# Down-projection weight streaming moved from the SP queue to the GpSimd queue, with separate semaphores for the first expert's load

A Trainium2 kernel in raw Bass, reviewed for correctness before it was run.

## The reference

~~~python
import jax
import jax.numpy as jnp
from jax import lax
import numpy as np
D_MODEL = 1024
BATCH = 1
SEQ = 256
DEPTH = 1
CHUNK = 64
D_MIX = D_MODEL
D_CONV = D_MIX // 2
D_LRU = D_MIX - D_CONV
CONV_GROUPS = 8
LRU_HEADS = 8
LRU_HEAD_DIM = D_LRU // LRU_HEADS
SHORT_CONV_WIDTH = 3
LRU_CONV_WIDTH = 4
LRU_C = 8.0
IN_COLS = 3 * D_CONV + 2 * D_LRU
N_EXPERTS = 32
TOP_K = 4
D_EXPERT = D_MODEL
SWIGLU_LIMIT = 7.0
SWIGLU_ALPHA = 1.702
EXPERT_BLOCK = 256
LN_EPS = 1e-5
DEEPNORM_ALPHA = (2.0 * DEPTH) ** 0.25
DEEPNORM_BETA = (8.0 * DEPTH) ** -0.25
kernel_name = "hybrid_conv_rglru_moe_deepnorm"
def _layer_norm(x, g, b):
    xf = x.astype(jnp.float32)
    mu = jnp.mean(xf, axis=-1, keepdims=True)
    var = jnp.mean(jnp.square(xf - mu), axis=-1, keepdims=True)
    return ((xf - mu) * lax.rsqrt(var + LN_EPS) * g.astype(jnp.float32) + b.astype(jnp.float32)).astype(x.dtype)
def _causal_depthwise_conv(u, w):
    k = w.shape[0]
    return lax.conv_general_dilated(
        u, w[:, None, :].astype(u.dtype), window_strides=(1,), padding=[(k - 1, 0)],
        dimension_numbers=('NWC', 'WIO', 'NWC'), feature_group_count=u.shape[-1])
def _linear_recurrence_combine(left, right):
    a_l, b_l = left
    a_r, b_r = right
    return a_l * a_r, a_r * b_l + b_r
def _rg_lru(u, w_r, b_r, w_i, b_i, lam):
    bsz, seq, width = u.shape
    uh = u.reshape(bsz, seq, LRU_HEADS, LRU_HEAD_DIM)
    r = jax.nn.sigmoid((jnp.einsum('bshi,hij->bshj', uh, w_r).reshape(bsz, seq, width) + b_r).astype(jnp.float32))
    i = jax.nn.sigmoid((jnp.einsum('bshi,hij->bshj', uh, w_i).reshape(bsz, seq, width) + b_i).astype(jnp.float32))
    log_a = -LRU_C * r * jax.nn.softplus(-lam.astype(jnp.float32))
    a = jnp.exp(log_a)
    b = jnp.sqrt(-jnp.expm1(2.0 * log_a)) * (i * u.astype(jnp.float32))
    _, h = lax.associative_scan(_linear_recurrence_combine, (a, b), axis=1)
    return h.astype(u.dtype)
def _mixer(x, w_in, conv_w, lru_conv_w, lru_conv_b, w_rgate, b_rgate, w_igate, b_igate, lru_lambda, w_out):
    proj = jnp.einsum('bsd,dc->bsc', x, w_in)
    c_b, c_c, c_h, r_x, r_g = jnp.split(
        proj, [D_CONV, 2 * D_CONV, 3 * D_CONV, 3 * D_CONV + D_LRU], axis=-1)
    y_conv = c_b * _causal_depthwise_conv(c_c * c_h, conv_w)
    u = _causal_depthwise_conv(r_x, lru_conv_w) + lru_conv_b
    y_lru = _rg_lru(u, w_rgate, b_rgate, w_igate, b_igate, lru_lambda) * jax.nn.gelu(r_g)
    mix = jnp.concatenate([y_conv, y_lru], axis=-1)
    return jnp.einsum('bsc,cd->bsd', mix, w_out)
def _moe(x, w_router, b_router, w_gu, b_gu, w_dn, b_dn):
    bsz, seq, d = x.shape
    n_tok = bsz * seq
    n_assign = n_tok * TOP_K
    n_blocks = -(-n_assign // EXPERT_BLOCK) + N_EXPERTS
    xt = x.reshape(n_tok, d)
    logits = (xt @ w_router + b_router).astype(jnp.float32)
    top_v, top_e = lax.top_k(logits, TOP_K)
    gates = jax.nn.softmax(top_v, axis=-1).astype(x.dtype)
    flat_e = top_e.reshape(-1)
    order = jnp.argsort(flat_e)
    e_sorted = flat_e[order]
    counts = jnp.bincount(flat_e, length=N_EXPERTS)
    padded = (counts + EXPERT_BLOCK - 1) // EXPERT_BLOCK * EXPERT_BLOCK
    pad_end = jnp.cumsum(padded)
    pad_start = pad_end - padded
    grp_start = jnp.cumsum(counts) - counts
    dest = pad_start[e_sorted] + jnp.arange(n_assign) - grp_start[e_sorted]
    x_pad = jnp.zeros((n_blocks * EXPERT_BLOCK, d), x.dtype).at[dest].set(xt[order // TOP_K])
    block_e = jnp.minimum(
        jnp.searchsorted(pad_end, jnp.arange(n_blocks) * EXPERT_BLOCK, side='right'), N_EXPERTS - 1)
    def expert_block(args):
        xb, e = args
        h = xb @ w_gu[e] + b_gu[e]
        h_glu = jnp.minimum(h[:, :D_EXPERT], SWIGLU_LIMIT)
        h_lin = jnp.clip(h[:, D_EXPERT:], -SWIGLU_LIMIT, SWIGLU_LIMIT)
        act = h_glu * jax.nn.sigmoid(SWIGLU_ALPHA * h_glu) * (h_lin + 1.0)
        return act @ w_dn[e] + b_dn[e]
    y_pad = lax.map(expert_block, (x_pad.reshape(n_blocks, EXPERT_BLOCK, d), block_e))
    y_pad = y_pad.reshape(n_blocks * EXPERT_BLOCK, d)
    slot = jnp.zeros((n_assign,), dest.dtype).at[order].set(dest)
    y = y_pad[slot].reshape(n_tok, TOP_K, d)
    return jnp.einsum('tkd,tk->td', y, gates).reshape(bsz, seq, d)
def setup_inputs(seed: int = 0) -> dict:
    key = jax.random.key(seed)
    ks = jax.random.split(key, 22)
    f32 = jnp.float32
    nrm = lambda k, shape, s: jax.random.normal(k, shape, f32) * s
    u = jax.random.uniform(ks[11], (DEPTH, D_LRU), f32, minval=0.9, maxval=0.999)
    s = u ** (1.0 / LRU_C)
    lru_lambda = jnp.log(s) - jnp.log1p(-s)
    return {
        "x": nrm(ks[0], (BATCH, SEQ, D_MODEL), 1.0),
        "w_in": nrm(ks[1], (DEPTH, D_MODEL, IN_COLS), D_MODEL ** -0.5),
        "conv_w": nrm(ks[2], (DEPTH, SHORT_CONV_WIDTH, D_CONV), SHORT_CONV_WIDTH ** -0.5),
        "lru_conv_w": nrm(ks[3], (DEPTH, LRU_CONV_WIDTH, D_LRU), LRU_CONV_WIDTH ** -0.5),
        "lru_conv_b": nrm(ks[4], (DEPTH, D_LRU), 0.01),
        "w_rgate": nrm(ks[5], (DEPTH, LRU_HEADS, LRU_HEAD_DIM, LRU_HEAD_DIM), LRU_HEAD_DIM ** -0.5),
        "b_rgate": nrm(ks[6], (DEPTH, D_LRU), 0.01),
        "w_igate": nrm(ks[7], (DEPTH, LRU_HEADS, LRU_HEAD_DIM, LRU_HEAD_DIM), LRU_HEAD_DIM ** -0.5),
        "b_igate": nrm(ks[8], (DEPTH, D_LRU), 0.01),
        "lru_lambda": lru_lambda,
        "w_out": nrm(ks[9], (DEPTH, D_MIX, D_MODEL), D_MIX ** -0.5 * DEEPNORM_BETA),
        "ln1_g": 1.0 + nrm(ks[10], (DEPTH, D_MODEL), 0.02),
        "ln1_b": nrm(ks[12], (DEPTH, D_MODEL), 0.02),
        "w_router": nrm(ks[13], (DEPTH, D_MODEL, N_EXPERTS), D_MODEL ** -0.5),
        "b_router": nrm(ks[14], (DEPTH, N_EXPERTS), 0.01),
        "w_gate_up": nrm(ks[15], (DEPTH, N_EXPERTS, D_MODEL, 2 * D_EXPERT), D_MODEL ** -0.5),
        "b_gate_up": nrm(ks[16], (DEPTH, N_EXPERTS, 2 * D_EXPERT), 0.01),
        "w_down": nrm(ks[17], (DEPTH, N_EXPERTS, D_EXPERT, D_MODEL), D_EXPERT ** -0.5 * DEEPNORM_BETA),
        "b_down": nrm(ks[18], (DEPTH, N_EXPERTS, D_MODEL), 0.01),
        "ln2_g": 1.0 + nrm(ks[19], (DEPTH, D_MODEL), 0.02),
        "ln2_b": nrm(ks[20], (DEPTH, D_MODEL), 0.02),
    }
def reference(x, w_in, conv_w, lru_conv_w, lru_conv_b, w_rgate, b_rgate, w_igate, b_igate, lru_lambda,
              w_out, ln1_g, ln1_b, w_router, b_router, w_gate_up, b_gate_up, w_down, b_down, ln2_g, ln2_b):
    for l in range(DEPTH):
        mixed = _mixer(x, w_in[l], conv_w[l], lru_conv_w[l], lru_conv_b[l], w_rgate[l], b_rgate[l],
                       w_igate[l], b_igate[l], lru_lambda[l], w_out[l])
        x = _layer_norm(DEEPNORM_ALPHA * x + mixed, ln1_g[l], ln1_b[l])
        ffn = _moe(x, w_router[l], b_router[l], w_gate_up[l], b_gate_up[l], w_down[l], b_down[l])
        x = _layer_norm(DEEPNORM_ALPHA * x + ffn, ln2_g[l], ln2_b[l])
    return x
_drawn_inputs = setup_inputs
def setup_inputs(seed=0):
    import zlib
    import numpy as np
    out = dict(_drawn_inputs(seed))
    spreads = {}
    factors = {'lru_conv_b': 3.111,
     'b_rgate': 64.0,
     'b_igate': 44.491,
     'b_router': 3.451,
     'b_gate_up': 8.0,
     'b_down': 8.0,
     'ln2_g': 8.054,
     'ln2_b': 8.37}
    for name, (base, spread) in spreads.items():
        noise = np.random.default_rng([zlib.crc32(name.encode()), seed]).standard_normal(out[name].shape)
        drawn = base * np.exp(spread * noise) if base else spread * noise
        out[name] = jnp.asarray(drawn.astype(out[name].dtype))
    for name, factor in factors.items():
        out[name] = (out[name] * factor).astype(out[name].dtype)
    return out
~~~

## The kernel before

This version passed the check below.

Parts that the change does not touch are left out, as marked.

~~~python
from contextlib import ExitStack
import concourse.bass as bass
from concourse import mybir
F32 = mybir.dt.float32
BF16 = mybir.dt.bfloat16
I32 = mybir.dt.int32
U32 = mybir.dt.uint32
ALU = mybir.AluOpType
ACT = mybir.ActivationFunctionType
AX = mybir.AxisListType
P = 128
SLOTS = 32
GROUPS = P // SLOTS
LRU_C = 8.0
SWIGLU_LIMIT = 7.0
SWIGLU_ALPHA = 1.702
LN_EPS = 1e-5
TOP_K = 4
GELU_IN = 2.0 * (2.0 / 3.141592653589793) ** 0.5
GELU_CUBE = 0.044715
TINY = 1e-35
NO_LOGIT = -3.0e38
TAKEN = 3.0e38
def trunk(nc, x, w_in, conv_w, lru_conv_w, lru_conv_b, w_rgate, b_rgate, w_igate, b_igate, lru_lambda, w_out,
          ln1_g, ln1_b, w_router, b_router, w_gate_up, b_gate_up, w_down, b_down, ln2_g, ln2_b, out):
    SEQ, D = x.shape[1], x.shape[2]
    KT = D // P
    TH = SEQ // P
    C = D // 2
    CT = C // P
    E = w_router.shape[2]
    F = w_down.shape[2]
    HD = w_rgate.shape[2]
    CW = conv_w.shape[1]
    LW = lru_conv_w.shape[1]
    alpha = (2.0 * x.shape[0]) ** 0.25
    assert (SEQ, D, E, F) == (256, 1024, 32, 1024) and 2 * HD == P
    QF = F // GROUPS
    MAXB = TOP_K * SEQ // SLOTS + E
    GC = 4
    DC = 2
    GK = KT // GC
    PIECE = 512
    RX, RG, CC, CH, CB = range(5)
    COLS = {RX: 3 * C, RG: 3 * C + C, CC: C, CH: 2 * C, CB: 0}
    with ExitStack() as ctx:
        def sb(name, shape, dt=F32):
            return ctx.enter_context(nc.sbuf_tensor(name, shape, dt))
        def sem(name):
            return ctx.enter_context(nc.semaphore(name))
        gu_buf = sb("gu_buf", [P, 2, KT, 2 * F])
        dn_buf = sb("dn_buf", [P, KT, D])
        xs = sb("xs", [P, TH, D])
        turned = sb("turned", [P, KT, SEQ])
# ... lines 55 to 58 left out
        stack_ident = sb("stack_ident", [P, E])
        slot_iota = sb("slot_iota", [P, GROUPS, SLOTS])
        slot_count = sb("slot_count", [P, SLOTS])
        before = sb("before", [P, P], BF16)
        ones_bf = sb("ones_bf", [P, P], BF16)
        block_base = sb("block_base", [P, MAXB + 1])
        part_iota = sb("part_iota", [P, 1])
        b_rout = sb("b_rout", [P, E])
        scaled_ident = sb("scaled_ident", [P, P])
        onehot = sb("onehot", [P, TH, GROUPS, SLOTS])
        gated = sb("gated", [P, TH, P])
        back = sb("back", [P, TH * P])
# ... lines 71 to 74 left out
        act_t = sb("act_t", [P, KT, SLOTS])
        bias_sel = sb("bias_sel", [P, GROUPS, SLOTS])
        places = sb("places", [P, TH, E])
        gates = sb("gates", [P, TH, E])
        small = sb("small", [P, 512])
        bounds = sb("bounds", [1, E + 1], I32)
        expert_of = sb("expert_of", [1, P], I32)
        w_piece = gu_buf[:, 1].rearrange("p (s a) (b n) -> p s (a b) n", s=4, n=PIECE)
        piece_slot = {RX: 0, RG: 1, CC: 2, CH: 3, CB: 0}
        w_out_v = gu_buf[:, 1, 2:6].rearrange("p a (b n) -> p (a b) n", n=D)
        scratch = dn_buf[:].rearrange("p q n -> p (q n)")
        at = [0]
        def take(n):
            at[0] += n
            return scratch[:, at[0] - n:at[0]]
        rx = take(CT * (SEQ + LW - 1)).rearrange("p (i t) -> p i t", i=CT)
        cv = take(CT * (SEQ + CW - 1)).rearrange("p (i t) -> p i t", i=CT)
# ... lines 92 to 100 left out
        turned_v = turned[:].rearrange("p k t -> p (k t)")
        mix_v = mix[:].rearrange("p k t -> p (k t)")
        y_sb = mix_v[:, 0:QF]
        b_dn = mix_v[:, QF:2 * QF]
        b_gu = turned_v[:, 0:2 * QF]
        gates_t = turned_v[:, 2 * QF:2 * QF + SEQ]
        dn_extra = [late[:, 0, :], late[:, 1, :], mix_v[:, D:2 * D], turned_v[:, D:2 * D]]
        ident_v = ident[:].rearrange("p (j e) -> p j e", j=GROUPS)
        sel_bf = bias_sel[:].rearrange("p j s -> p (j s)")[:, 0:E].bitcast(BF16).rearrange("p (h e) -> p h e", h=TH)
        prm = small[:, 0:64]
        N_PRM = CT * (LW + CW + 4)
        ln1_cols = prm[:, N_PRM:N_PRM + 2 * KT].rearrange("p (v k) -> p v k", v=2)
        off_lw, off_cw, off_lb, off_br, off_bi, off_lam = [CT * v for v in (0, LW, LW + CW, LW + CW + 1, LW + CW + 2, LW + CW + 3)]
        ps = ctx.enter_context(nc.psum_tensor("ps", [P, 8, 512], F32))
        HB, Y0, Y1, TB = 4, 5, 6, 7
        RB, YB = Y0, Y1
        def half(bank, n):
            return ps[:, bank, 256 * n:256 * n + 256]
        def mixed(h, c):
            return ps[:, 2 * h + c, :]
        def summed(h, c):
            return ps[:, 2 * c:2 * c + 2, QF * h:QF * (h + 1)]
        def like(v, tile):
            return tile.rearrange("p (a n) -> p a n", a=2) if len(v.shape) == 3 else tile
        S = {n: sem(n) for n in (
            "x_in0", "x_in1", "params_in", "matrices_in", "router_in", "wout_in0", "wout_in1", "ln1_in", "ln2_in", "bgu_in", "bdn_in", "extra_in", "stored",
            "ident_ok", "consts", "params_zero", "matrices_zero", "closed_zero",
            "params_ps", "params_ok", "xt_ps", "xt_act", "xt_dve", "proj", "rx_sb", "rg_sb", "cc_sb", "u_ok", "lam_ok", "lam_sig",
            "softplus_ok", "gates_ps", "gate_sb", "tanh_ok", "tanh_kept", "sqrt_ok", "gelu_in", "gelu_sig", "ch_used",
            "mix_lru", "mix_conv", "lru_out_ps", "out_ps",
            "wsum_in", "wsum_ps", "wr_ok", "v_ok", "var_ok", "centred", "rstd_ok", "x1_ok", "vt_ps", "vt_sb", "lpart_ps", "lpart_sb", "logits_ps", "top_ok", "exp_in", "exp_ok",
            "gates_ok", "gates_t_ps", "gates_t_ok", "sel_ok", "rank_ps", "closed_ok", "closed_ps", "bounds_ok",
            "onehot0", "rows0_ps",
            "rows_t_ok", "sel_bias", "h_ps", "onehot_ok", "y_sb", "back_sb", "rows_ps", "gated_ok", "back_ps", "act_ok",
            "act_t_sb", "y_ps", "glu_ok", "lin_ok", "scaled_ok", "sig_ok",
            "acc_done", "fin_var", "fin_centred", "fin_rstd", "fin_ok", "dve_link", "pool_link")}
        w_in_s = [sem(f"w_in{i}") for i in range(5)]
        rx_in = [sem(f"rx_in{i}") for i in range(3)]
        gu_in = [[sem(f"gu_in{b}{c}") for c in range(GC)] for b in range(2)]
        dn_in = [sem(f"dn_in{c}") for c in range(DC)]
        gu_used = [sem(f"gu_used{c}") for c in range(GC - 1)] + [S["h_ps"]]
        dn_used = [sem("dn_used0"), S["y_ps"]]
        gu_src = w_gate_up[0].rearrange("e (p k) n -> e p (k n)", p=P)
        dn_src = w_down[0].rearrange("e (p q) n -> e p (q n)", p=P)
        DK = KT // DC
        GRUN, DRUN = GK * 2 * F, DK * D
        def gu_chunk(b, c):
            return gu_buf[:, b, GK * c:GK * (c + 1), :].rearrange("p k n -> p (k n)")
        def dn_chunk(c):
            return dn_buf[:, DK * c:DK * (c + 1), :].rearrange("p q n -> p (q n)")
        w_in_src = w_in[0].rearrange("(k p) n -> p k n", p=P)
        w_out_src = w_out[0].rearrange("(k p) n -> p k n", p=P)
        x_src = x[0].rearrange("(h p) d -> p h d", p=P)
        out_dst = out[0].rearrange("(h p) d -> p h d", p=P)
        block = ctx.enter_context(nc.Block())
        @block.sync
        def _(sp):
            def load_gu(e, b, c):
                return sp.dma_start(gu_chunk(b, c), gu_src[e][:, GRUN * c:GRUN * (c + 1)]).then_inc(gu_in[b][c], 16)
            def load_dn(e, c):
                return sp.dma_start(dn_chunk(c), dn_src[e][:, DRUN * c:DRUN * (c + 1)]).then_inc(dn_in[c], 16)
            for h in range(TH):
                sp.dma_start(xs[:, h, :], x_src[:, h, :]).then_inc(S[f"x_in{h}"], 16)
            for k0, k1, landed in ((0, 2, rx_in[0]), (2, 4, rx_in[1]), (4, KT, rx_in[2])):
                sp.dma_start(w_piece[:, piece_slot[RX], k0:k1, :], w_in_src[:, k0:k1, COLS[RX]:COLS[RX] + PIECE]).then_inc(landed, 16)
            for i in (RG, CC, CH):
                sp.dma_start(w_piece[:, piece_slot[i]], w_in_src[:, :, COLS[i]:COLS[i] + PIECE]).then_inc(w_in_s[i], 16)
            sp.wait_ge(S["proj"], 1)
            sp.dma_start(w_piece[:, piece_slot[CB]], w_in_src[:, :, COLS[CB]:COLS[CB] + PIECE]).then_inc(w_in_s[CB], 16)
            for c in range(2):
                load_gu(0, 0, c)
            sp.wait_ge(S["proj"], 2)
            sp.dma_start(w_out_v[:, 0:CT], w_out_src[:, CT:KT]).then_inc(S["wout_in0"], 16)
            for c in range(2, GC):
                load_gu(0, 0, c)
            sp.wait_ge(S["proj"], 3)
            sp.dma_start(w_out_v[:, CT:KT], w_out_src[:, 0:CT]).then_inc(S["wout_in1"], 16)
            sp.wait_ge(S["gates_ps"], 2)
            sp.dma_start(late[:, 0, :], ln1_g[0:1, :].to_broadcast([P, D])).then_inc(S["ln1_in"], 16)
            sp.dma_start(late[:, 1, :], ln1_b[0:1, :].to_broadcast([P, D])).then_inc(S["ln1_in"], 16)
            sp.wait_ge(S["proj"], 4)
            load_gu(1, 1, 3)
            sp.wait_ge(S["proj"], 5)
            load_gu(1, 1, 0)
            bias_src = b_gate_up[0].rearrange("e (two j n) -> j e two n", two=2, j=GROUPS)
            for j in range(GROUPS):
                sp.dma_start(b_gu[E * j:E * (j + 1), :].rearrange("p (two n) -> p two n", two=2), bias_src[j]).then_inc(S["bgu_in"], 16)
            def load_extra(j):
                sp.dma_start(dn_extra[j], dn_src[1][:, D * j:D * (j + 1)]).then_inc(S["extra_in"], 16)
            load_extra(3)
            sp.wait_ge(S["mix_lru"], 1)
            sp.wait_ge(S["mix_conv"], 2)
            for c in range(DC):
                load_dn(0, c)
            sp.wait_ge(S["lru_out_ps"], 1)
            load_gu(1, 1, 1)
            sp.wait_ge(S["out_ps"], 2 * TH)
            load_gu(1, 1, 2)
            sp.wait_ge(S["lpart_ps"], TH)
            load_extra(2)
            for j in range(GROUPS):
                sp.dma_start(b_dn[E * j:E * (j + 1), :], b_down[0][:, QF * j:QF * (j + 1)]).then_inc(S["bdn_in"], 16)
            sp.wait_ge(S["centred"], 2 * TH)
            load_extra(0)
            sp.wait_ge(S["bounds_ok"], 1)
            def blocks_before(e):
                return sp.value_load(bounds[0:1, bass.ds(e, 1)], min_val=1, max_val=MAXB)
            def stream_gu(e, b, chunks=range(GC)):
                used = blocks_before(e - 1)
                for c in chunks:
                    sp.wait_ge(gu_used[c], used)
                    sp.dma_start(gu_chunk(b, c),
                                 gu_src[bass.ds(e, 1)].rearrange("o p r -> p (o r)")[:, GRUN * c:GRUN * (c + 1)]).then_inc(gu_in[b][c], 16)
            def stream_dn_chunk(e, c, used):
                sp.wait_ge(dn_used[c], used)
                sp.dma_start(dn_chunk(c), dn_src[bass.ds(e, 1)].rearrange("o p r -> p (o r)")[:, DRUN * c:DRUN * (c + 1)]).then_inc(dn_in[c], 16)
            def stream_dn(e):
                used = blocks_before(e)
                for c in range(DC):
                    stream_dn_chunk(e, c, used)
            stream_gu(2, 0, range(0, GC // 2))
            sp.wait_ge(S["x1_ok"], 2 * TH)
            load_extra(1)
            stream_gu(2, 0, range(GC // 2, GC))
            after_0 = blocks_before(1)
            stream_dn_chunk(1, 1, after_0)
            stream_dn_chunk(2, 0, after_0)
            stream_gu(3, 1, range(0, GC // 2))
            stream_dn_chunk(2, 1, blocks_before(2))
            stream_gu(3, 1, range(GC // 2, GC))
            with sp.Fori(2, E // 2) as pair:
                stream_dn(pair * 2 - 1)
                stream_gu(pair * 2, 0)
                stream_dn(pair * 2)
                stream_gu(pair * 2 + 1, 1)
            stream_dn(E - 1)
            sp.dma_start(late[:, 0, :], ln2_g[0:1, :].to_broadcast([P, D])).then_inc(S["ln2_in"], 16)
            sp.dma_start(late[:, 1, :], ln2_b[0:1, :].to_broadcast([P, D])).then_inc(S["ln2_in"], 16)
            for h in range(TH):
                for c in range(2):
                    sp.wait_ge(S["fin_ok"], 2 * h + c + 1)
                    sp.dma_start(out_dst[:, h, 512 * c:512 * c + 512], xs[:, h, 512 * c:512 * c + 512]).then_inc(S["stored"], 16)
            sp.wait_ge(S["stored"], 16 * 2 * TH)
        @block.gpsimd
        def _(pool):
            links = [0]
            def link(ins):
                links[0] += 1
                ins.then_inc(S["pool_link"], 1)
                pool.wait_ge(S["pool_link"], links[0])
            nc.gpsimd.memset(params_in, 0.0).then_inc(S["params_zero"], 1)
            link(nc.gpsimd.memset(ident[:], 0.0))
            nc.gpsimd.affine_select(out=ident[:], in_=ident[:], compare_op=ALU.not_equal, fill=1.0, base=0,
                                    pattern=[[-1, P]], channel_multiplier=1).then_inc(S["ident_ok"], 1)
            nc.gpsimd.memset(late[:, 0, 0:CT * P], 0.0).then_inc(S["matrices_zero"], 1)
            nc.gpsimd.memset(late[:, 1, 0:CT * P], 0.0).then_inc(S["matrices_zero"], 1)
            nc.gpsimd.iota(slot_iota[:], pattern=[[0, GROUPS], [1, SLOTS]], base=0, channel_multiplier=0,
                           allow_small_or_imprecise_dtypes=True)
            nc.gpsimd.iota(slot_count[:], pattern=[[1, SLOTS]], base=1, channel_multiplier=0,
                           allow_small_or_imprecise_dtypes=True)
            nc.gpsimd.iota(block_base[:], pattern=[[SLOTS, MAXB + 1]], base=0, channel_multiplier=0,
                           allow_small_or_imprecise_dtypes=True)
            nc.gpsimd.iota(part_iota[:], pattern=[[0, 1]], base=0, channel_multiplier=1,
                           allow_small_or_imprecise_dtypes=True)
            link(nc.gpsimd.memset(gated[:, 0, :], 1.0))
            link(nc.gpsimd.affine_select(out=gated[:, 1, :], in_=gated[:, 0, :], compare_op=ALU.is_gt, fill=0.0, base=0,
                                         pattern=[[1, P]], channel_multiplier=-1))
            nc.gpsimd.tensor_copy(before[:], gated[:, 1, :])
            nc.gpsimd.tensor_copy(ones_bf[:], gated[:, 0, :])
            pool.wait_ge(S["ident_ok"], 1)
            nc.gpsimd.tensor_scalar(scaled_ident[:], ident[:], alpha, None, ALU.mult)
            nc.gpsimd.memset(closed, 0.0).then_inc(S["closed_zero"], 1)
            nc.gpsimd.memset(small[:, 380:382], -0.5).then_inc(S["consts"], 1)
            for h in range(TH):
                pool.wait_ge(S["var_ok"], h + 1)
                nc.gpsimd.tensor_tensor(small[:, 374 + h:375 + h], small[:, 370 + h:371 + h], small[:, 380:381], ALU.pow).then_inc(S["rstd_ok"], 1)
            for h in range(TH):
                pool.wait_ge(S["fin_var"], h + 1)
                nc.gpsimd.tensor_tensor(small[:, 374 + h:375 + h], small[:, 370 + h:371 + h], small[:, 380:381], ALU.pow).then_inc(S["fin_rstd"], 1)
        @block.scalar
        def _(act):
            act.wait_ge(S["params_zero"], 1)
            row = 0
            for src, n in ((lru_conv_w[0].rearrange("k (i p) -> (k i) p", p=P), LW), (conv_w[0].rearrange("k (i p) -> (k i) p", p=P), CW),
                           (lru_conv_b[0].rearrange("(i p) -> i p", p=P), 1), (b_rgate[0].rearrange("(i p) -> i p", p=P), 1),
                           (b_igate[0].rearrange("(i p) -> i p", p=P), 1), (lru_lambda[0].rearrange("(i p) -> i p", p=P), 1),
                           (ln1_g[0].rearrange("(i p) -> i p", p=P), KT // CT), (ln1_b[0].rearrange("(i p) -> i p", p=P), KT // CT)):
                act.dma_start(params_in[row:row + n * CT, :], src).then_inc(S["params_in"], 16)
                row += n * CT
            for b in (0, 2):
                act.wait_ge(S["xt_ps"], b + 1)
                nc.scalar.copy(turned[:, 2 * b:2 * b + 2, :], ps[:, b, :].rearrange("p (k t) -> p k t", k=2)).then_inc(S["xt_act"], 1)
            act.wait_ge(S["matrices_zero"], 2)
            for dst, src in ((wr_bd, w_rgate), (wi_bd, w_igate)):
                heads = src[0].rearrange("(i two) r c -> two r i c", two=2)
                for s in range(2):
                    act.dma_start(dst[HD * s:HD * (s + 1), :, HD * s:HD * (s + 1)], heads[s]).then_inc(S["matrices_in"], 16)
            act.dma_start(wr[:], w_router[0].rearrange("(k p) e -> p k e", p=P)).then_inc(S["router_in"], 16)
            act.dma_start(b_rout[:], b_router[0:1, :].to_broadcast([P, E])).then_inc(S["router_in"], 16)
            act.wait_ge(S["lam_ok"], 1)
            nc.scalar.activation(small[:, 80:84], small[:, 76:80], ACT.Sigmoid).then_inc(S["lam_sig"], 1)
            act.wait_ge(S["proj"], 1)
            for b in range(2):
                nc.scalar.copy(rx[:, 2 * b:2 * b + 2, LW - 1:], ps[:, 4 + b, :].rearrange("p (i t) -> p i t", i=2)).then_inc(S["rx_sb"], 1)
            act.wait_ge(S["proj"], 2)
            for b in range(2):
                nc.scalar.copy(gel[:, 2 * b:2 * b + 2, :], ps[:, 6 + b, :].rearrange("p (i t) -> p i t", i=2)).then_inc(S["rg_sb"], 1)
            for n, (dst, off) in enumerate(((rgate, off_br), (igate, off_bi))):
                act.wait_ge(S["gates_ps"], n + 1)
                act.wait_ge(S["params_ok"], 1)
                for i in range(CT):
                    nc.scalar.activation(dst[:, i, :], half(4 + 2 * n + i // 2, i % 2), ACT.Sigmoid,
                                         bias=prm[:, off + i:off + i + 1]).then_inc(S["gate_sb"], 1)
            act.wait_ge(S["softplus_ok"], 1)
            act.wait_ge(S["gate_sb"], CT)
            for i in range(CT):
# ... lines 317 to 334 left out
            nc.scalar.copy(gates_t, half(TB, 0)).then_inc(S["gates_t_ok"], 1)
            act.wait_ge(S["bounds_ok"], 1)
            n_blocks = act.value_load(bounds[0:1, E:E + 1], min_val=1, max_val=MAXB)
            with act.Fori(0, n_blocks) as g:
                now = g + 1
                act.wait_ge(S["glu_ok"], now)
# ... lines 341 to 346 left out
        def _(dve):
            V = nc.vector
# ... lines 349 to 353 left out
            def in_blocks(v):
                return v.rearrange("p (a q) -> p q a", q=KT)
            V.memset(rx[:, :, 0:LW - 1], 0.0)
            V.memset(cv[:, :, 0:CW - 1], 0.0)
# ... lines 358 to 439 left out
            V.tensor_reduce(wsum[:, E:2 * E], folded.rearrange("p k e -> p e k"), AX.X, ALU.add).then_inc(S["wsum_in"], 1)
            final = small[:, 0:48].rearrange("p (h j s) -> p h j s", h=TH, j=GROUPS)
            stats = small[:, 336:360].rearrange("p (h c s) -> p h c s", h=TH, c=2)
            mv = small[:, 360:364].rearrange("p (h s) -> p h s", h=TH)
            def norm_stats(h, c):
                return V.bn_stats(stats[:, h, c, :], xs[:, h, 512 * c:512 * c + 512])
            def final_stats(h, j):
                return V.bn_stats(final[:, h, j, :], ps[:, j, QF * h:QF * (h + 1)])
            def norm_variance(h, from_stats, var_sem):
                link(V.bn_aggr(mv[:, h, :], from_stats[:, h, :, :]))
                V.tensor_scalar(small[:, 370 + h:371 + h], mv[:, h, 1:2], LN_EPS, None, ALU.add).then_inc(var_sem, 1)
            def centre(h, c, src, dst, gains, done):
                return V.scalar_tensor_tensor(dst, src, mv[:, h, 0:1], like(dst, gains[:, 512 * c:512 * c + 512]),
                                              ALU.subtract, ALU.mult).then_inc(done, 1)
            def scale(h, c, src, dst, biases, done):
                return V.scalar_tensor_tensor(dst, src, small[:, 374 + h:375 + h], like(src, biases[:, 512 * c:512 * c + 512]),
                                              ALU.mult, ALU.add).then_inc(done, 1)
            def residual(h, c):
# ... lines 458 to 460 left out
                dve.wait_ge(S["v_ok"], 2 * h + c + 1)
                return norm_stats(h, c)
            def scale_0(c):
                dve.wait_ge(S["centred"], c + 1)
# ... lines 465 to 484 left out
            def choose(h):
# ... lines 486 to 489 left out
                link(V.memset(top[:, h, TOP_K:], NO_LOGIT))
                return V.match_replace(taken[:, h, :], top[:, h, :], lgx[:, h, :], TAKEN)
            dve.wait_ge(S["ln1_in"], 32)
            residual(0, 0)
# ... lines 494 to 521 left out
            ins.then_inc(S["onehot0"], 1)
            V.tensor_copy(bias_sel[:], ident_v[:, :, 0:1].to_broadcast([P, GROUPS, SLOTS])).then_inc(S["sel_bias"], 1)
            dve.wait_ge(S["rows0_ps"], 1)
            V.transpose(rows_t[:], in_blocks(half(Y0, 0))).then_inc(S["rows_t_ok"], 1)
# ... lines 526 to 531 left out
            V.memset(zero, 0.0)
            V.memset(bounds[:, 0:1], 0)
            link(V.tensor_scalar(nb_s, nb_i, SLOTS.bit_length() - 1, None, ALU.logical_shift_right))
            link(V.tensor_copy(nb, nb_s))
            link(V.tensor_tensor_scan(ends, nb, zero, 0.0, ALU.add, ALU.add))
            V.tensor_copy(bounds[0:1, 1:E + 1], ends[0:1, :]).then_inc(S["bounds_ok"], 1)
            link(V.tensor_scalar(small[:, 96:128], ends, part_iota[:], None, ALU.is_le))
            dve.wait_ge(S["closed_zero"], 1)
# ... lines 540 to 554 left out
            def pick(base, column):
                for h in range(TH):
                    ins = V.tensor_scalar(onehot[:, h], slot_iota[:], base, column(h), ALU.add, ALU.is_equal)
                return ins
            n_blocks = dve.value_load(bounds[0:1, E:E + 1], min_val=1, max_val=MAXB)
            with dve.Fori(0, n_blocks) as g:
                now = g + 1
                e = dve.value_load(expert_of[0:1, bass.ds(g, 1)], min_val=0, max_val=E - 1)
                e_next = dve.value_load(expert_of[0:1, bass.ds(now, 1)], min_val=0, max_val=E - 1)
                for h in range(TH):
                    ins = V.tensor_scalar(gated[:, h, :], onehot[:, h].rearrange("p j s -> p (j s)"), gates[:, h, bass.ds(e, 1)], None, ALU.mult)
                ins.then_inc(S["gated_ok"], 1)
                dve.wait_ge(S["gated_ok"], now)
                pick(block_base[:, bass.ds(now, 1)], lambda h: places[:, h, bass.ds(e_next, 1)]).then_inc(S["onehot_ok"], 1)
                dve.wait_ge(S["h_ps"], now)
                V.tensor_scalar(glu[:], half(HB, 0), SWIGLU_LIMIT, None, ALU.min).then_inc(S["glu_ok"], 1)
# ... lines 571 to 579 left out
                V.transpose(rows_t[:], in_blocks(half(RB, 0))).then_inc(S["rows_t_ok"], 1)
                V.tensor_copy(bias_sel[:], ident_v[:, :, bass.ds(e_next, 1)].to_broadcast([P, GROUPS, SLOTS])).then_inc(S["sel_bias"], 1)
                dve.wait_ge(S["back_ps"], now)
            dve.wait_ge(S["ln2_in"], 32)
            dve.wait_ge(S["acc_done"], 1)
            for h in range(TH):
                for j in range(GROUPS):
                    ins = final_stats(h, j)
                link(ins)
# ... lines 589 to 600 left out
        def _(pe):
            T = nc.tensor
# ... lines 603 to 655 left out
            def mixer_out(n, h, c, k):
                return T.matmul(ps[:, 2 * h + c, :], mix[:, k, P * h:P * (h + 1)], w_out_v[:, n, 512 * c:512 * c + 512],
                                start=(n == 0), stop=(n == KT - 1))
            for n in range(CT):
# ... lines 660 to 683 left out
            def start_sum():
                for j in range(GROUPS):
                    for h in range(TH):
                        T.matmul(ps[:, j, QF * h:QF * (h + 1)], scaled_ident[:], xs[:, h, QF * j:QF * (j + 1)],
                                 start=(h == 0), stop=False, skip_group_check=True)
            per = KT // GROUPS
            def route_part(h):
                pe.wait_ge(S["vt_sb"], 2 * h + 2)
                for m in range(per):
                    for j in range(GROUPS):
                        ins = T.matmul(ps[SLOTS * j:SLOTS * (j + 1), HB + h, 0:P], wr[:, per * j + m, :], x1t[:, h, per * j + m, :],
                                       start=(m == 0), stop=(m == per - 1))
# ... lines 696 to 713 left out
            def gather():
                for h in range(TH):
                    for j in range(GROUPS):
                        ins = T.matmul(ps[SLOTS * j:SLOTS * (j + 1), Y0, 0:QF], onehot[:, h, 0, :], xs[:, h, QF * j:QF * (j + 1)],
                                       start=(h == 0), stop=(h == TH - 1))
                return ins
            def gather_first():
                pe.wait_ge(S["x1_ok"], 2)
                for j in range(GROUPS):
                    T.matmul(ps[SLOTS * j:SLOTS * (j + 1), Y0, 0:QF], onehot[:, 0, 0, :], xs[:, 0, QF * j:QF * (j + 1)], start=True, stop=False)
                for j in range(GROUPS):
                    T.matmul(ps[SLOTS * j:SLOTS * (j + 1), Y0, 0:QF], onehot[:, 1, 0, :], late[:, 1, QF * j:QF * (j + 1)], start=False, stop=False)
                pe.wait_ge(S["centred"], 4)
                for j in range(GROUPS):
                    ins = T.matmul(ps[SLOTS * j:SLOTS * (j + 1), Y0, 0:QF], hot_scaled, xs[:, 1, QF * j:QF * (j + 1)], start=False, stop=True)
                return ins
            def turn(bank, src):
                for b in range(2):
                    ins = T.transpose(ps[:, bank, P * b:P * (b + 1)], src[:, P * b:P * (b + 1)], ident[:])
                return ins
            def combine(h, stationary, moving):
                for j in range(GROUPS):
                    ins = T.matmul(ps[:, j, QF * h:QF * (h + 1)], stationary[SLOTS * j:SLOTS * (j + 1), P * h:P * (h + 1)],
                                   moving[SLOTS * j:SLOTS * (j + 1), :], start=False, stop=False, skip_group_check=True)
                return ins
            keep_warm(Y1, 4)
            pe.wait_ge(S["onehot0"], 1)
            gather_first().then_inc(S["rows0_ps"], 1)
            pe.wait_ge(S["bgu_in"], 16 * GROUPS)
            def turn_gates():
                pe.wait_ge(S["gates_ok"], 1)
                for h in range(TH):
                    for j in range(GROUPS):
                        ins = T.matmul(ps[E * j:E * (j + 1), TB, P * h:P * (h + 1)], gates[:, h, :], ident[:], start=True, stop=True)
                ins.then_inc(S["gates_t_ps"], 1)
            def expert_block(prior, now, b, loads, down, first=False):
                pe.wait_ge(S["sel_bias"], now)
                for j in range(GROUPS):
                    T.matmul(ps[SLOTS * j:SLOTS * (j + 1), HB, :], bias_sel[:, j, :], b_gu, start=True, stop=False)
                pe.wait_ge(S["rows_t_ok"], now)
                for c in range(GC):
                    pe.wait_ge(gu_in[b][c], loads)
                    for k in range(GK * c, GK * (c + 1)):
                        for j in range(GROUPS):
                            ins = T.matmul(ps[SLOTS * j:SLOTS * (j + 1), HB, :],
                                           rows_t[:, k, :],
                                           gu_buf[:, b, k, :].rearrange("p (two n) -> p two n", two=2)[:, :, QF * j:QF * (j + 1)],
                                           start=False, stop=(k == KT - 1))
                    ins.then_inc(gu_used[c], 1)
                    if first and c == 0:
                        pe.wait_ge(S["closed_ok"], 1)
                        T.transpose(ps[:, Y1, 0:P], closed, ident[:]).then_inc(S["closed_ps"], 1)
                    if first and c == 2:
                        turn_gates()
                pe.wait_ge(S["onehot_ok"], now)
                if first:
                    pe.wait_ge(S["x1_ok"], 2 * TH)
                gather().then_inc(S["rows_ps"], 1)
                if first:
                    start_sum()
                else:
                    pe.wait_ge(S["y_sb"], prior)
                    pe.wait_ge(S["back_sb"], prior)
                    for h in range(TH):
                        combine(h, back, y_sb)
                pe.wait_ge(S["gated_ok"], now)
                if first:
                    pe.wait_ge(S["gates_t_ok"], 1)
                turn(TB, gated[:].rearrange("p h n -> p (h n)")).then_inc(S["back_ps"], 1)
                pe.wait_ge(S["act_t_sb"], now)
                for m in range(DC):
                    landed, count, weights = down[m]
                    pe.wait_ge(landed, count)
                    for q in range(DK):
                        for j in range(GROUPS):
                            ins = T.matmul(ps[SLOTS * j:SLOTS * (j + 1), YB, 0:QF], act_t[:, DK * m + q, :],
                                           weights[q][:, QF * j:QF * (j + 1)],
                                           start=(m == 0 and q == 0), stop=(m == DC - 1 and q == DK - 1))
                    ins.then_inc(dn_used[m], 1)
            def down_at(m, count):
                return dn_in[m], count, [dn_buf[:, DK * m + j, :] for j in range(DK)]
            def expert(e, b, loads, down):
                first = pe.value_load(bounds[0:1, bass.ds(e, 1)], min_val=1, max_val=MAXB - 1)
                end = pe.value_load(bounds[0:1, bass.ds(e + 1, 1)], min_val=1, max_val=MAXB)
                with pe.Fori(first, end) as g:
                    expert_block(g, g + 1, b, loads, down)
            down_0 = [down_at(m, 16) for m in range(DC)]
            expert_block(0, 1, 0, 16, down_0, first=True)
            pe.wait_ge(S["bounds_ok"], 1)
            end = pe.value_load(bounds[0:1, 1:2], min_val=1, max_val=MAXB)
            with pe.If(end > 1):
                with pe.Fori(1, end) as g:
                    expert_block(g, g + 1, 0, 16, down_0)
            expert(1, 1, 16, [(S["extra_in"], 16 * GROUPS, dn_extra), down_at(1, 32)])
            def pair_of_experts(pair):
                for b in range(2):
                    e = pair * 2 + b
                    expert(e, b, (pair + 1) * 16, [down_at(0, e * 16), down_at(1, (e + 1) * 16)])
            with pe.Fori(1, E // 2 - 1) as pair:
                pair_of_experts(pair)
            pe.wait_ge(S["bdn_in"], 16 * GROUPS)
            pe.wait_ge(S["gates_t_ok"], 1)
            for h in range(TH):
                combine(h, gates_t, b_dn)
            with pe.Fori(E // 2 - 1, E // 2) as pair:
                pair_of_experts(pair)
            n_blocks = pe.value_load(bounds[0:1, E:E + 1], min_val=1, max_val=MAXB)
            pe.wait_ge(S["y_sb"], n_blocks)
            pe.wait_ge(S["back_sb"], n_blocks)
            combine(0, back, y_sb)
            combine(1, back, y_sb).then_inc(S["acc_done"], 1)
_INS = ["x", "w_in", "conv_w", "lru_conv_w", "lru_conv_b", "w_rgate", "b_rgate", "w_igate", "b_igate", "lru_lambda", "w_out",
        "ln1_g", "ln1_b", "w_router", "b_router", "w_gate_up", "b_gate_up", "w_down", "b_down", "ln2_g", "ln2_b"]
def kernel(**inputs):
    import numpy as _np
    import concourse.bacc as _bacc
    from concourse.bass_utils import run_bass_kernel_spmd as _run
    nc = _bacc.Bacc("TRN2", target_bir_lowering=False, num_devices=1)
    arrays, args = {}, []
    for name in _INS:
        a = _np.ascontiguousarray(inputs[name])
        arrays[f"in_{name}_dram"] = a
        args.append(nc.dram_tensor(f"in_{name}_dram", a.shape, mybir.dt.from_np(a.dtype), kind="ExternalInput").ap())
    shape = _np.shape(inputs["x"])
    args.append(nc.dram_tensor("out_0_dram", shape, F32, kind="ExternalOutput").ap())
    trunk(nc, *args)
    r = _run(nc, [arrays], core_ids=[0])
    return r.results[0]["out_0_dram"]
~~~

## The change

The change takes the per-expert down-projection loads off the SP instruction stream, so that SP streams only gate/up weights and neither stream waits behind the other. GpSimd, idle between the two layer norms, now waits for the tensor engine to release each half of `dn_buf` and issues the next expert's load. SP still loads expert 0, which gets its own semaphores `dn_first`, so `dn_in` counts only GpSimd loads and the tensor engine's thresholds drop by one load. A one-element GpSimd multiply on a spare cell sits between each wait and its DMA.

~~~diff
--- before.py
+++ after.py
@@ -136,8 +136,9 @@
             "acc_done", "fin_var", "fin_centred", "fin_rstd", "fin_ok", "dve_link", "pool_link")}
         w_in_s = [sem(f"w_in{i}") for i in range(5)]
         rx_in = [sem(f"rx_in{i}") for i in range(3)]
         gu_in = [[sem(f"gu_in{b}{c}") for c in range(GC)] for b in range(2)]
+        dn_first = [sem(f"dn_first{c}") for c in range(DC)]
         dn_in = [sem(f"dn_in{c}") for c in range(DC)]
         gu_used = [sem(f"gu_used{c}") for c in range(GC - 1)] + [S["h_ps"]]
         dn_used = [sem("dn_used0"), S["y_ps"]]
         gu_src = w_gate_up[0].rearrange("e (p k) n -> e p (k n)", p=P)
@@ -157,9 +158,9 @@
         def _(sp):
             def load_gu(e, b, c):
                 return sp.dma_start(gu_chunk(b, c), gu_src[e][:, GRUN * c:GRUN * (c + 1)]).then_inc(gu_in[b][c], 16)
             def load_dn(e, c):
-                return sp.dma_start(dn_chunk(c), dn_src[e][:, DRUN * c:DRUN * (c + 1)]).then_inc(dn_in[c], 16)
+                return sp.dma_start(dn_chunk(c), dn_src[e][:, DRUN * c:DRUN * (c + 1)]).then_inc(dn_first[c], 16)
             for h in range(TH):
                 sp.dma_start(xs[:, h, :], x_src[:, h, :]).then_inc(S[f"x_in{h}"], 16)
             for k0, k1, landed in ((0, 2, rx_in[0]), (2, 4, rx_in[1]), (4, KT, rx_in[2])):
                 sp.dma_start(w_piece[:, piece_slot[RX], k0:k1, :], w_in_src[:, k0:k1, COLS[RX]:COLS[RX] + PIECE]).then_inc(landed, 16)
@@ -210,31 +211,17 @@
                 for c in chunks:
                     sp.wait_ge(gu_used[c], used)
                     sp.dma_start(gu_chunk(b, c),
                                  gu_src[bass.ds(e, 1)].rearrange("o p r -> p (o r)")[:, GRUN * c:GRUN * (c + 1)]).then_inc(gu_in[b][c], 16)
-            def stream_dn_chunk(e, c, used):
-                sp.wait_ge(dn_used[c], used)
-                sp.dma_start(dn_chunk(c), dn_src[bass.ds(e, 1)].rearrange("o p r -> p (o r)")[:, DRUN * c:DRUN * (c + 1)]).then_inc(dn_in[c], 16)
-            def stream_dn(e):
-                used = blocks_before(e)
-                for c in range(DC):
-                    stream_dn_chunk(e, c, used)
             stream_gu(2, 0, range(0, GC // 2))
             sp.wait_ge(S["x1_ok"], 2 * TH)
             load_extra(1)
             stream_gu(2, 0, range(GC // 2, GC))
-            after_0 = blocks_before(1)
-            stream_dn_chunk(1, 1, after_0)
-            stream_dn_chunk(2, 0, after_0)
-            stream_gu(3, 1, range(0, GC // 2))
-            stream_dn_chunk(2, 1, blocks_before(2))
-            stream_gu(3, 1, range(GC // 2, GC))
+            stream_gu(3, 1)
             with sp.Fori(2, E // 2) as pair:
-                stream_dn(pair * 2 - 1)
                 stream_gu(pair * 2, 0)
-                stream_dn(pair * 2)
                 stream_gu(pair * 2 + 1, 1)
-            stream_dn(E - 1)
+            sp.wait_ge(dn_in[1], 16 * (E - 1))
             sp.dma_start(late[:, 0, :], ln2_g[0:1, :].to_broadcast([P, D])).then_inc(S["ln2_in"], 16)
             sp.dma_start(late[:, 1, :], ln2_b[0:1, :].to_broadcast([P, D])).then_inc(S["ln2_in"], 16)
             for h in range(TH):
                 for c in range(2):
@@ -273,8 +260,24 @@
             nc.gpsimd.memset(small[:, 380:382], -0.5).then_inc(S["consts"], 1)
             for h in range(TH):
                 pool.wait_ge(S["var_ok"], h + 1)
                 nc.gpsimd.tensor_tensor(small[:, 374 + h:375 + h], small[:, 370 + h:371 + h], small[:, 380:381], ALU.pow).then_inc(S["rstd_ok"], 1)
+            pool.wait_ge(S["bounds_ok"], 1)
+            def stream_dn_chunk(e, c, src, used):
+                pool.wait_ge(dn_used[c], used)
+                nc.gpsimd.tensor_tensor(small[0:1, 508:509], small[0:1, 509:510], small[0:1, 510:511], ALU.mult)
+                pool.dma_start(dn_chunk(c), src[:, DRUN * c:DRUN * (c + 1)]).then_inc(dn_in[c], 16)
+            def blocks_before(e):
+                return pool.value_load(bounds[0:1, bass.ds(e, 1)], min_val=1, max_val=MAXB)
+            link(nc.gpsimd.memset(small[0:1, 508:512], 0.0))
+            after_0 = blocks_before(1)
+            stream_dn_chunk(1, 1, dn_src[1], after_0)
+            stream_dn_chunk(2, 0, dn_src[2], after_0)
+            stream_dn_chunk(2, 1, dn_src[2], blocks_before(2))
+            with pool.Fori(3, E) as e:
+                used = blocks_before(e)
+                for c in range(DC):
+                    stream_dn_chunk(e, c, dn_src[bass.ds(e, 1)].rearrange("o p r -> p (o r)"), used)
             for h in range(TH):
                 pool.wait_ge(S["fin_var"], h + 1)
                 nc.gpsimd.tensor_tensor(small[:, 374 + h:375 + h], small[:, 370 + h:371 + h], small[:, 380:381], ALU.pow).then_inc(S["fin_rstd"], 1)
         @block.scalar
@@ -789,27 +792,27 @@
                             ins = T.matmul(ps[SLOTS * j:SLOTS * (j + 1), YB, 0:QF], act_t[:, DK * m + q, :],
                                            weights[q][:, QF * j:QF * (j + 1)],
                                            start=(m == 0 and q == 0), stop=(m == DC - 1 and q == DK - 1))
                     ins.then_inc(dn_used[m], 1)
-            def down_at(m, count):
-                return dn_in[m], count, [dn_buf[:, DK * m + j, :] for j in range(DK)]
+            def down_at(m, count, landed=dn_in):
+                return landed[m], count, [dn_buf[:, DK * m + j, :] for j in range(DK)]
             def expert(e, b, loads, down):
                 first = pe.value_load(bounds[0:1, bass.ds(e, 1)], min_val=1, max_val=MAXB - 1)
                 end = pe.value_load(bounds[0:1, bass.ds(e + 1, 1)], min_val=1, max_val=MAXB)
                 with pe.Fori(first, end) as g:
                     expert_block(g, g + 1, b, loads, down)
-            down_0 = [down_at(m, 16) for m in range(DC)]
+            down_0 = [down_at(m, 16, dn_first) for m in range(DC)]
             expert_block(0, 1, 0, 16, down_0, first=True)
             pe.wait_ge(S["bounds_ok"], 1)
             end = pe.value_load(bounds[0:1, 1:2], min_val=1, max_val=MAXB)
             with pe.If(end > 1):
                 with pe.Fori(1, end) as g:
                     expert_block(g, g + 1, 0, 16, down_0)
-            expert(1, 1, 16, [(S["extra_in"], 16 * GROUPS, dn_extra), down_at(1, 32)])
+            expert(1, 1, 16, [(S["extra_in"], 16 * GROUPS, dn_extra), down_at(1, 16)])
             def pair_of_experts(pair):
                 for b in range(2):
                     e = pair * 2 + b
-                    expert(e, b, (pair + 1) * 16, [down_at(0, e * 16), down_at(1, (e + 1) * 16)])
+                    expert(e, b, (pair + 1) * 16, [down_at(0, (e - 1) * 16), down_at(1, e * 16)])
             with pe.Fori(1, E // 2 - 1) as pair:
                 pair_of_experts(pair)
             pe.wait_ge(S["bdn_in"], 16 * GROUPS)
             pe.wait_ge(S["gates_t_ok"], 1)
~~~

## The check

The check is the build for the chip, then a run in the instruction-level simulator with its race detector on. The run must end, and the outputs must be finite and agree with the reference within bounds. The ways it can end:

A. it passes
B. a data race: two accesses to the same memory (SBUF, PSUM or DRAM) that nothing orders, a PSUM bank conflict among them
C. a semaphore race: a wait that different increments can meet, or an increment or clear that is not ordered with a wait and can change what the wait sees
D. deadlock or hang: instructions wait on each other for ever, whether the build finds the cycle, the simulator stops, or the run times out
E. NaN or inf turns up in an output or on the way
F. wrong values: finite, but they differ from the reference by more than the check allows
G. a read of memory that was never written or still holds another tile's data, or an access out of bounds
H. the build refuses the kernel: no space, an operand or instruction that the hardware rules do not allow, or a check of the builder such as low-precision accumulation
I. the chip stops the program with an error

## The review, before the run

**Counts on `dn_in`.** `dn_in[0]` receives experts 2..31, so after expert e it holds 16(e-1). The tensor engine waits on `down_at(0, (e - 1) * 16)`, which is 16 at e=2. `dn_in[1]` receives experts 1..31, so it holds 16e. The waits are `down_at(1, 16)` for expert 1 and `down_at(1, e * 16)` afterwards. Expert 0 uses `dn_first[c]`, incremented once per chunk by SP and waited at 16. SP's last wait, `16 * (E - 1)` = 496, is exactly the final value of `dn_in[1]`.

**Reuse of `dn_buf`.** `dn_used[0]` and `y_ps` rise once per block, and `bounds[e]` is the number of blocks before expert e.
- Chunk (1,1) waits for `bounds[1]`, so expert 0 has finished with chunk 1.
- Chunk (2,0) may also go at `bounds[1]`, because expert 1's first half is in `dn_extra`.
- Chunk (2,1) waits for `bounds[2]`, and the loop from 3 waits for `bounds[e]` on both chunks.
- GpSimd's first write follows SP's expert 0 write: the tensor engine waits on `dn_first` before the matmuls that raise `dn_used`.

**Mixed increments.** SP and GpSimd never increment the same down semaphore. Consecutive loads on one `dn_in[c]` are separated by the tensor engine consuming the earlier load and raising `dn_used`. This assumes at least one block per expert, as the old stream did.

**`late` before the ln2 loads.** `late` holds half of `dn_extra`. The removed `stream_dn(E - 1)` ordered its overwrite. Now `sp.wait_ge(dn_in[1], 16 * (E - 1))` follows a GpSimd DMA that itself waited for expert 30 to finish, so expert 1's reads are long past.

**Deadlock.** GpSimd enters the stream after both `rstd_ok` increments and after `bounds_ok`. It leaves after issuing expert 31, which needs only expert 30 done. It then reaches `fin_var`, raised only after `acc_done`. SP's gate/up loop depends only on `gu_used`. No cycle is visible.

**Register and operand rules.** `bounds` is read after `pool.wait_ge(S["bounds_ok"], 1)`. The dynamic source slice has the form SP already used. Each DMA is fp32 to fp32 over 128 partitions with 16 KiB runs, a modest descriptor count for the software path. The DMA page of the Trainium skill allows plain copies from GpSimd. Two added semaphores leave the total under the 256 on the core, of which some are reserved.

**The scratch cell.** This place deserves the least trust. `small[0:1, 508:512]` is memset through `link`, so the reads of columns 509 and 510 are initialised and ordered. Input and output columns are disjoint, so the multiplies have no read-after-write among themselves.

Every multiply does write column 508, however. Between the two chunks of one trip, no completion semaphore separates the two writes. They are on one engine, one partition and hence one Q7 core. The GpSimd page of the Trainium skill warns about consecutive instructions only where a different core wrote the partitions. If the detector treats same-engine write-after-write as unordered, this is a race. `dve.wait_ge(S["gated_ok"], now)` before `pick` shows the author sometimes guards same-engine reuse.

The second doubt is ownership of columns 508..511. The visible uses of `small` stop at 382, but some views are defined in lines not shown. `closed` is 128 columns wide and has no visible definition. If it occupied the tail of `small`, the memset after `bounds_ok` would be unordered with the tensor engine's transpose of `closed`. No visible line supports that placement.

**Numerics.** Arithmetic and accumulation order are unchanged, and the scratch product is zero times zero and never read.

The counts and buffer orders close. What remains is the treatment of the scratch cell.

Chances: A 57%, B 27%, C 3%, D 4%, E 1%, F 2%, G 1%, H 4%, I 1%.

Forecast: A

## The result

The version failed with a data race.

~~~text
RaceCondition: Single-core race (core 0)
WRITE(small) without proper synchronization with prior op WRITE(small) which is Pool instruction #25, but this WRITE is only synchronized with Pool instructions through #24.
Prior Instruction I-284 :  PL TensorTensor wait:S[y_ps]>=R[Pool_tmp_load_bounds_274] out=[dt.float32@small_set+508:[[512, 1], [1, 1]]] in=[dt.float32@small_set+509:[[512, 1], [1, 1]], dt.float32@small_set+510:[[512, 1], [1, 1]]] op=AluOpType.mult 
Current Instruction I-287 :  PL TensorTensor wait:S[dn_used0]>=R[Pool_tmp_load_bounds_274] out=[dt.float32@small_set+508:[[512, 1], [1, 1]]] in=[dt.float32@small_set+509:[[512, 1], [1, 1]], dt.float32@small_set+510:[[512, 1], [1, 1]]] op=AluOpType.mult 
~~~

## The repair

A later version passed the same check. Against the failing version:

~~~diff
--- before.py
+++ after.py
@@ -258,23 +258,22 @@
             nc.gpsimd.tensor_scalar(scaled_ident[:], ident[:], alpha, None, ALU.mult)
             nc.gpsimd.memset(closed, 0.0).then_inc(S["closed_zero"], 1)
             nc.gpsimd.memset(small[:, 380:382], -0.5).then_inc(S["consts"], 1)
             for h in range(TH):
                 pool.wait_ge(S["var_ok"], h + 1)
                 nc.gpsimd.tensor_tensor(small[:, 374 + h:375 + h], small[:, 370 + h:371 + h], small[:, 380:381], ALU.pow).then_inc(S["rstd_ok"], 1)
             pool.wait_ge(S["bounds_ok"], 1)
             def stream_dn_chunk(e, c, src, used):
                 pool.wait_ge(dn_used[c], used)
-                nc.gpsimd.tensor_tensor(small[0:1, 508:509], small[0:1, 509:510], small[0:1, 510:511], ALU.mult)
+                pool.wait_ge(S["bounds_ok"], 1)
                 pool.dma_start(dn_chunk(c), src[:, DRUN * c:DRUN * (c + 1)]).then_inc(dn_in[c], 16)
             def blocks_before(e):
                 return pool.value_load(bounds[0:1, bass.ds(e, 1)], min_val=1, max_val=MAXB)
-            link(nc.gpsimd.memset(small[0:1, 508:512], 0.0))
             after_0 = blocks_before(1)
             stream_dn_chunk(1, 1, dn_src[1], after_0)
             stream_dn_chunk(2, 0, dn_src[2], after_0)
             stream_dn_chunk(2, 1, dn_src[2], blocks_before(2))
             with pool.Fori(3, E) as e:
                 used = blocks_before(e)
                 for c in range(DC):
                     stream_dn_chunk(e, c, dn_src[bass.ds(e, 1)].rearrange("o p r -> p (o r)"), used)
             for h in range(TH):
~~~

## Which parts matter

Each of these was run through the same check:

- only the part of the repair at lines 267 to 267 (from `nc.gpsimd.tensor_tensor(small[0:1, 508:509], small[0:1, 509:510], smal`) of the failing version: passed the check
- only the part of the repair at lines 271 to 271 (from `link(nc.gpsimd.memset(small[0:1, 508:512], 0.0))`) of the failing version: read memory that it had not written, or went out of bounds ("RuntimeError: Attempt to read data for sbuf tensor small (id: 34) accessed memory that's uninitialized")

## Why

**The fault.** `stream_dn_chunk` issues this instruction on every call:

`nc.gpsimd.tensor_tensor(small[0:1, 508:509], small[0:1, 509:510], small[0:1, 510:511], ALU.mult)`

Every call writes the same element, column 508 of partition 0. The multiply has no `.then_inc`, and before the second call's multiply Pool waits on no increment of a later Pool instruction either, so nothing there stands for its completion. The one `link` in the new code covers the memset of columns 508 to 511, not the multiplies.

**Which two writes collide.** Both reported instructions wait against the register `Pool_tmp_load_bounds_274`. The earlier one waits on `y_ps`, the later on `dn_used0`.
- `dn_used[1]` is `y_ps`, and `dn_used[0]` is `dn_used0`.
- The two straight-line calls with the shared value `after_0` have that order: `stream_dn_chunk(1, 1, dn_src[1], after_0)`, then `stream_dn_chunk(2, 0, dn_src[2], after_0)`.
- In the loop body `c=0` is emitted before `c=1`, so there the `dn_used0` multiply would have the lower instruction number. The report therefore concerns the two straight-line calls, not a loop trip.

**Why the second wait does not order them.** The second call waits for `dn_used0` to reach `after_0`. The tensor engine raises that semaphore through `ins.then_inc(dn_used[m], 1)`, after the m=0 half of the down matmuls in each of expert 0's blocks. In each block the increment for m=0 comes before the one for m=1, so a `y_ps` count of `after_0` already implies the `dn_used0` count. None of these matmuls depends on the first multiply, so meeting the wait says nothing about its write. The message puts this as Pool instruction #25 against synchronization only through #24. The later calls, loop trips included, write the same cell again, also without an increment. The run stopped at the first pair, so no verdict on the later ones is shown.

**The repair.** The runs of parts decide.
- Line 267 alone, where the multiply gives way to `pool.wait_ge(S["bounds_ok"], 1)`, passes. This is the cure. No write to column 508 remains in the stream, so the check is not merely silenced. No visible line reads column 508, so no result is lost.
- Line 271 alone, which deletes the memset, fails with an uninitialized read of `small`. The multiply stays and its inputs, columns 509 and 510, are no longer written. Once the multiply is gone, the memset serves no visible line and its removal is tidying.

The new wait orders nothing by value. The same wait stands ahead of `stream_dn_chunk`, no visible line lowers `bounds_ok`, and 1 is already reached.

**Not settled.**
- Whether dropping the multiply with nothing in its place would pass was not run. The report prints the `dn_used` waits on the multiplies themselves, so the instruction after each wait may matter to how the wait is carried.
- Whether in the failing version the DMA was properly held behind a wait carried by a multiply is not shown. The run ended at `small`, before any verdict on the second call's write to `dn_buf`.
- Giving each multiply its own completion semaphore and wait was not run either. `link` would not serve in `pool.Fori(3, E)`: its threshold is a number fixed at build time, while the semaphore would rise on every trip.

## On a chip

To this pair of writes, probably only the checker objects; whether each DMA was held behind its wait is a separate matter that is not shown. Both writes come from one engine to one partition, hence one Q7 core; the Trainium skill's GPSIMD page gives its stale-read warning for partitions written by a different core, both products are zero times zero, and no visible line reads column 508. No chip run is shown, and some views of `small` are in lines left out.

## The review in hindsight

The review found the very cell and the very hazard, called it the place that deserves the least trust, gave B 27% and still forecast A. The sentence "They are on one engine, one partition and hence one Q7 core." is true; the step that went wrong is the weight put on it. The review used an argument about the chip to discount a question about the race detector, which it then left open with "If the detector treats same-engine write-after-write as unordered, this is a race."

The code could have tipped that balance. The multiply carries no `.then_inc`, and nothing that Pool waits on before the second multiply proves its completion. The version that passed the check guards same-engine reuse even where no value is passed on: `dve.wait_ge(S["gated_ok"], now)` stands between multiplies that read `onehot` and the `pick` that overwrites it. The review quoted that line, yet weighed it only as something "the author sometimes guards".

It also placed the hazard "Between the two chunks of one trip". The first collision lies earlier, between the two straight-line calls with `after_0`. Its remark that the multiplies have no read-after-write is true but does not cover two writes to one address.

Its counts on `dn_in`, its buffer orders and its deadlock argument are consistent with the repaired version passing unchanged in those lines.

## What to carry to other kernels

When a helper called several times or from a loop writes a fixed scratch address, check write-after-write between consecutive calls, even on one engine and even if the value is never read. Look for the completion increment, the instruction's own or a later one on its engine, through which a wait could order it; between the two reported writes here there was none, and a wait raised by another engine's unrelated work does not help. Whether the hazard does harm on the chip and whether the race detector rejects it are separate questions. If the scratch result is unused, removing the write is a cleaner cure than ordering it, but check first whether the instruction carries a wait that a later one relies on.
